# A change to a kernel

A Trainium2 kernel in raw Bass. Each change is traced through the code before it is run; then its result is given, and at the end why.

## The inputs

From the reference program:

~~~python
D_MODEL = 1024
BATCH = 1
SEQ = 512
DEPTH = 2
GRID_W = 64
CTX_LEN = 256
HEAD_DIM = 64
N_GROUPS = 4
GROUP_WIDTH = D_MODEL // N_GROUPS
MIX_WIDTH = N_GROUPS * GROUP_WIDTH
N_HEADS = GROUP_WIDTH // HEAD_DIM
N_KV_HEADS = N_HEADS // 2
KV_WIDTH = N_KV_HEADS * HEAD_DIM
WIN = 128
BLOCK = 128
NA_ROWS = 8
NA_COLS = 16
HGRN_CHUNK = 64
D_FF = 256 * ((8 * D_MODEL // 3 + 255) // 256)
CONV_W = 3
ROPE_BASE = 10000.0
ALPHA = (2 * DEPTH) ** 0.25
BETA = (8 * DEPTH) ** -0.25
EPS = 1e-6
IN_SPLIT = (GROUP_WIDTH, KV_WIDTH, KV_WIDTH,
            GROUP_WIDTH, KV_WIDTH, KV_WIDTH,
            GROUP_WIDTH, GROUP_WIDTH, GROUP_WIDTH, GROUP_WIDTH, GROUP_WIDTH,
            GROUP_WIDTH, GROUP_WIDTH, GROUP_WIDTH)
IN_WIDTH = sum(IN_SPLIT)
kernel_name = 'hybrid_parallel_groups_dit_block'
_drawn_inputs = setup_inputs
def setup_inputs(seed: int = 0) -> dict:
    key = jax.random.key(seed)
    ks = jax.random.split(key, 19)
    f32 = jnp.float32
    nrm = lambda k, shape, s: jax.random.normal(k, shape, f32) * s
    return {
        'x': nrm(ks[0], (BATCH, SEQ, D_MODEL), 1.0),
        'c': nrm(ks[1], (BATCH, D_MODEL), 1.0),
        'ctx': nrm(ks[2], (BATCH, CTX_LEN, D_MODEL), 1.0),
        'c_ctx': nrm(ks[3], (D_MODEL,), 1.0),
        'w_mod': nrm(ks[4], (DEPTH, D_MODEL, 6 * D_MODEL), 0.5 * D_MODEL ** -0.5),
        'b_mod': nrm(ks[5], (DEPTH, 6 * D_MODEL), 0.02),
        'w_in': nrm(ks[6], (DEPTH, D_MODEL, IN_WIDTH), D_MODEL ** -0.5),
        'w_out': nrm(ks[7], (DEPTH, MIX_WIDTH, D_MODEL), BETA * MIX_WIDTH ** -0.5),
        'ln_g': 1.0 + nrm(ks[8], (DEPTH, 2, D_MODEL), 0.02),
        'ln_b': nrm(ks[9], (DEPTH, 2, D_MODEL), 0.02),
        'attn_sink': nrm(ks[10], (DEPTH, N_HEADS), 1.0),
        'qk_norm': 1.0 + nrm(ks[11], (DEPTH, 2, HEAD_DIM), 0.02),
        'hgrn_lb_logits': nrm(ks[12], (2, DEPTH, GROUP_WIDTH), 1.0),
        'hgrn_onorm': 1.0 + nrm(ks[13], (DEPTH, GROUP_WIDTH), 0.02),
        'na_rpb': nrm(ks[14], (DEPTH, N_HEADS, 2 * NA_ROWS - 1, 2 * NA_COLS - 1), 0.1),
        'ffn_w_up': nrm(ks[15], (DEPTH, D_MODEL, 2 * D_FF), D_MODEL ** -0.5),
        'ffn_conv_w': nrm(ks[16], (DEPTH, CONV_W, 2 * D_FF), CONV_W ** -0.5),
        'ffn_conv_b': nrm(ks[17], (DEPTH, 2 * D_FF), 0.02),
        'ffn_w_down': nrm(ks[18], (DEPTH, D_FF, D_MODEL), BETA * D_FF ** -0.5),
    }
def setup_inputs(seed=0):
    import zlib
    import numpy as np
    out = dict(_drawn_inputs(seed))
    spreads = {}
    factors = {'ctx': 6.257,
     'c_ctx': 2.754,
     'b_mod': 5.721,
     'attn_sink': 64.0,
     'qk_norm': 8.0,
     'hgrn_lb_logits': 8.0,
     'hgrn_onorm': 47.695,
     'na_rpb': 64.0,
     'ffn_conv_b': 8.0}
    for name, (base, spread) in spreads.items():
        noise = np.random.default_rng([zlib.crc32(name.encode()), seed]).standard_normal(out[name].shape)
        drawn = base * np.exp(spread * noise) if base else spread * noise
        out[name] = jnp.asarray(drawn.astype(out[name].dtype))
    for name, factor in factors.items():
        out[name] = (out[name] * factor).astype(out[name].dtype)
    return out
~~~

## The kernel

This version passes the check below. Parts that the changes do not touch are left out, as marked.

~~~python
import concourse.bass as bass
from concourse import mybir
from contextlib import ExitStack
import math
D_MODEL, SEQ, CTX, DEPTH = 1024, 512, 256, 2
P = 128
KT = D_MODEL // P
TOK = SEQ + CTX
NLT, NCT = SEQ // P, CTX // P
NT = NLT + NCT
HEADS, HD = 4, 64
D_FF = 256 * ((8 * D_MODEL // 3 + 255) // 256)
# ... lines 13 to 17 left out
LEVELS = 7
GRID_W, NA_ROWS, NA_COLS = 64, 8, 16
BIAS_ROWS = 2 * NA_ROWS - 2
# ... lines 21 to 32 stand in the diff
        return [("feat", b, w) for w in (1, 0) for b in range(2)]
    if s in FEATURE:
        return [("feat", b, w) for w in range(1 + ctx) for b in range(2)]
    return [("tok", p, 0) for p in range(2 + ctx)]
ORDERS = ((QC, GC, IC, QB, KVB, FCF, FCB, QA, KVA, VD, QD, KD),
          (QC, GC, IC, FCF, FCB, QA, KVA, QB, KVB, VD, QD, KD))
PIECES = 4
UNITS = 4 * NT
def mixer_jobs(l):
    whole = lambda s: [(("in", l, s, 0), p) for p in slot_parts(l, s)]
    order = ORDERS[l]
# ... lines 44 to 50 stand in the diff
    if gate == 3:
        mixed += forget[:2]
        early, flow = forget[2:], [p for s in order[gate + 1:] for p in whole(s)]
# ... lines 54 to 59 left out
    for i, (key, part) in enumerate(early):
        jobs.append((key, part, [2 * i // len(early) - 2] * PIECES))
    for key, part in flow:
        steps = [at + span(part) * q / PIECES for q in range(PIECES)]
        jobs.append((key, part, [int(t / total * (UNITS + 1)) for t in steps]))
        at += span(part)
    return mixed, jobs
def weight_splits(l):
# ... lines 68 to 70 left out
    for key, _, at in jobs:
# ... lines 72 to 78 left out
    for at in range(own_slots[-1] + 2, len(order)):
        b, need = begin[at - 1], begin[at]
        for q in range(PIECES):
            i = b + 2 if order[at] == QD else b + 1 + (q // 2 if need >= b + 3 else 0)
# ... lines 83 to 89 stand in the diff
        own, beside = mixer_jobs(l)
        behind, late = weight_splits(l)
        for n, (key, _) in enumerate(own):
            u.append(key)
            if n in behind:
                u.append(("in", l, ORDERS[l][behind[n]], 0))
        for i in range(-2, UNITS + 1):
# ... lines 97 to 103 stand in the diff
                if nxt:
                    u.append(("mod", l + 1, nxt.pop(0), 0))
        assert not nxt
        u += [("down", l, n, g) for n in range(2) for g in range(DN_GROUPS)]
    return u
USES = uses()
STREAM = list(dict.fromkeys(USES))
SLOT_AT = {key: n for n, key in enumerate(STREAM)}
def ring_plan():
    final = {key: n for n, key in enumerate(USES)}
    places = RING + 1
# ... lines 115 to 122 stand in the diff
        holder[place] = n
    return plan
PLAN = ring_plan()
ENTRY = 2 * TOK + 2 * 512
def hybrid_backbone(nc, weights, x, ctx_in, consts, masks, params, bias_d, ln_rows, kept, out):
# ... lines 128 to 132 left out
    def sb(name, cols, dt=f32):
        starts[name] = -(-nc.sbuf_base // 32) * 32
        return stack.enter_context(nc.sbuf_tensor(name, [P, cols], dt))
    def sem(name):
        return stack.enter_context(nc.semaphore(name))
    with stack:
        H = sb("H", NT * D_MODEL)
        X = sb("X", KT * TOK)
        U = sb("U", 21504)
        W = sb("W", 9984)
        WR = sb("WR", RING * SLOT)
        CN = sb("CN", 1024)
        MK = sb("MK", 2 * LEVELS * 64, u8)
# ... lines 146 to 149 left out
        PS = [stack.enter_context(nc.psum_tensor(f"PS{i}", [P, 1024], f32)) for i in range(4)]
# ... lines 151 to 157 left out
        WL = nc.alloc_sbuf_tensor_at("WL", [P, RING * SLOT], f32r, offset=starts["WR"])
        def bank(n, cols=512):
            return PS[n // 2][:, (n % 2) * 512:(n % 2) * 512 + cols]
# ... lines 161 to 183 left out
        mk4 = MK[:, :].rearrange("p (d m t) -> p d m t", d=2, m=LEVELS)
# ... lines 185 to 207 left out
        places = [WR[:, r * SLOT:(r + 1) * SLOT] for r in range(RING)] + [U[:, 3072:3072 + SLOT]]
# ... lines 209 to 221 left out
        def raw_piece(t, l, at, q):
            place = PLAN[SLOT_AT["in", l, ORDERS[l][at], 0]][0]
# ... lines 224 to 240 left out
        AT = [[W[:, 8192 + (2 * d + i) * 256:8192 + (2 * d + i + 1) * 256].rearrange("p (h t) -> p h t", h=2)
               for i in range(2)] for d in range(2)]
        SS = W[:, 9216:9728].rearrange("p (d b v) -> p d b v", d=2, b=2)
        KDT = [W[:, 9728 + i * 128:9728 + (i + 1) * 128] for i in range(2)]
# ... lines 245 to 263 left out
        w_arrived = [sem(f"w_arrived{r}") for r in range(RING + 1)]
# ... lines 265 to 272 left out
        dve_step = sem("dve_step")
# ... lines 274 to 320 left out
        qe = sem("qe")
        ke = sem("ke")
# ... lines 323 to 328 stand in the diff
        o_out = sem("o_out")
        s_new = sem("s_new")
# ... lines 331 to 362 left out
        mac_done = sem("mac_done")
        def has_ctx(l):
            return l + 1 < DEPTH
        def tiles(l):
            return NT if has_ctx(l) else NLT
# ... lines 368 to 380 left out
        n_dve = MOD_FIRST
        for j in jobs:
            if j.kind == "mod":
# ... lines 384 to 398 left out
        for j in jobs:
            if j.kind == "mod":
                fresh.append(MOD_FIRST + n_mac)
                n_mac += 1
                j.mac = n_mac
# ... lines 404 to 441 left out
        for l in range(DEPTH):
            for g in "ABD":
                for t in range(tiles(l)):
                    for p in range(2):
# ... lines 446 to 449 left out
                        elif g == "A":
# ... lines 451 to 454 left out
                        a.keys = list(range(a.lo, a.hi)) + [NLT + c for c in range(NCT)]
# ... lines 456 to 472 left out
        for l in range(DEPTH):
            au = atts_of[l]
            first = n_chunk
            for i in range(len(au) + 2):
# ... lines 477 to 487 left out
                if SCAN_OUT <= i < SCAN_OUT + (4 if has_ctx(l) else 2):
# ... lines 489 to 491 left out
                for part in parts:
                    c = Job()
                    c.a, c.kind, c.lo, c.hi, c.eng = part
                    c.index, c.n = n_chunk, n_chunk - first
# ... lines 496 to 503 left out
                    elif c.kind == "root":
# ... lines 505 to 507 left out
        n_c = n_m = 0
        for key in STREAM:
            if key[0] == "up":
                for half in range(2):
                    u = Job()
                    u.kind, u.l, u.j, u.half, u.key = "up", key[1], key[2], half, key
# ... lines 514 to 524 stand in the diff
                n_m += 1
            else:
                c += 1
            u.done = (c, n_m)
# ... lines 529 to 537 left out
        def ga_before(m):
            return sum(4 if has_ctx(l) else 2 for l, _ in res[:m])
# ... lines 540 to 545 left out
        release = {}
        for i in range(MOD_FIRST):
            release["mod", 0, i, 0] = (mod_prod, i + 1)
        for j in jobs:
            release[j.key] = (mod_prod, MOD_FIRST + j.mac) if j.kind == "mod" else (job_sum, j.sum)
        for u in ups:
# ... lines 552 to 558 stand in the diff
        n_q = n_used = 0
        for m, (l, i) in enumerate(res):
            total = FT if i else KT
            for n in range(2):
                single = KT - 4 if i == 0 else (FT - 2, FT - 6)[n]
                for k in range(total):
# ... lines 565 to 572 left out
                    q.key = ("down" if i else "out", l, n, k // KDN)
                    q.entry = entries[i][q.i % len(entries[i])]
                    q.before = k_tiles[m][q.i - len(entries[i])].done if q.i >= len(entries[i]) else None
                    release[q.key] = (rows_low, q.q + 1)
# ... lines 577 to 579 left out
        for j in jobs:
            if j.kind != "mod":
# ... lines 582 to 590 left out
        def rows_of(q):
            return places[PLAN[SLOT_AT[q.key]][0]][:, (q.k % KDN) * 512:(q.k % KDN) * 512 + 512]
        def before_up(l):
            n = max(n for n in range(SLOT_AT["up", l, 0, 0]) if PLAN[n][0] == 0)
            return release[STREAM[n]]
# ... lines 596 to 599 left out
        def quads_end(l):
            return atts_of[l][-1].quad + 1
        def unit_end(l):
# ... lines 603 to 609 stand in the diff
            return bank(2 + 2 * (u.g % 2) + hh)[:, 0:LEVELS * 64]
        def mod_bank(n):
            return bank(2 + n % 4)
# ... lines 613 to 616 left out
        restored = [tiles(0), NLT, NLT]
        def restored_by(m):
            return sum(restored[:m])
        def turned(u, hh):
            return bank(2 + 2 * (u.g % 2) + hh)[:, LEVELS * 64:LEVELS * 64 + 64]
# ... lines 622 to 625 left out
        def _(sp):
            for dst, src in ((PR[:, 0:1312], params), (CN[:, :], consts), (W[:, 0:2 * LEVELS * 64], masks)):
                sp.dma_start(dst, src).then_inc(consts_in, 16)
            sp.dma_start(h3[:, 0:NLT, :], x.rearrange("(t p) d -> p t d", p=P)).then_inc(h_in, 16)
            for n, key in enumerate(STREAM):
                place, count, before = PLAN[n]
                if before is not None:
# ... lines 633 to 639 stand in the diff
                sp.dma_start(places[place][:, 0:cols], weights[n, :, 0:cols]).then_inc(w_arrived[place], 16)
        @block.tensor
        def _(pe):
            def slot(key):
                place, count, _ = PLAN[SLOT_AT[key]]
                pe.wait_ge(w_arrived[place], 16 * count)
                return places[place]
            def mod_products(n, key):
                wk = slot(key).rearrange("p (k c) -> p k c", k=KT)
                for k in range(KT):
                    rows = slice(32 * (k % 4), 32 * (k % 4) + 32)
                    mm = pe.matmul(mod_bank(n)[rows, 0:256], cond[:, k, :], wk[:, k, :],
                                   start=(k < 4), stop=(k >= 4), tile_position=(0, 32 * (k % 4)))
                mm.then_inc(mod_prod, 1)
            def mod_columns(n):
                pe.wait_ge(mod_copied, n + 1)
                for jj in range(2):
                    mm = pe.matmul(mod_bank(n)[:, 256 + 2 * jj:258 + 2 * jj], modrow[:, n % 4, jj * P:(jj + 1) * P], pick,
# ... lines 658 to 664 stand in the diff
                                       start=True, stop=True)
                mm.then_inc(mod_sum, 1)
# ... lines 667 to 693 left out
            for i in range(MOD_FIRST):
                if i >= 4:
                    pe.wait_ge(mod_done, i - 3)
                mod_products(i, ("mod", 0, i, 0))
                if i >= 1:
                    mod_columns(i - 1)
            mod_columns(MOD_FIRST - 1)
# ... lines 701 to 794 left out
            def hgrn(l):
                us = units_of[l]
# ... lines 797 to 800 left out
                def score_maps(u):
                    par = u.g % 2
                    pe.wait_ge(qe, u.no + 1)
                    pe.wait_ge(zeroed, l + 2)
                    for m in range(LEVELS):
                        w = P >> (m + 1)
                        for hh in range(2):
                            rows = slice(64 * hh, 64 * hh + 64)
# ... lines 809 to 811 left out
                def turn_keys(u):
                    for hh in range(2):
                        rows = slice(64 * hh, 64 * hh + 64)
                        mm = pe.transpose(turned(u, hh), KE[u.g % 2][rows, 7, :], ident[rows, rows])
                    mm.then_inc(kdt, 1)
                def outputs(u):
                    vslice = ci[:, u.t, u.b * P:(u.b + 1) * P]
                    if u.ns >= 1:
                        pe.wait_ge(s_new, u.ns)
                    if u.no >= 1:
                        pe.wait_ge(o_out, u.no)
                    if u.out:
                        ob = bank(6)
                        pe.wait_ge(atd, u.no + 1)
                        if u.step >= 1:
                            prev = [w for w in us if w.d == u.d and w.b == u.b and w.step == u.step - 1][0]
                            pe.wait_ge(s_new, prev.ns + 1)
# ... lines 829 to 836 left out
                    if u.state:
                        pe.wait_ge(kd_in, u.ns + 1)
                        pe.matmul(bank(6)[:, 256:256 + P], KDT[u.ns % 2], vslice, start=True, stop=True).then_inc(kv_sum, 1)
                for i in range(len(us) + 1):
                    if i < len(us):
                        u = us[i]
                        pe.wait_ge(ke, u.g + 1)
                        if i >= 2:
                            if us[i - 2].out:
                                pe.wait_ge(atd, us[i - 2].no + 1)
                            if us[i - 2].state:
                                pe.wait_ge(kd_in, us[i - 2].ns + 1)
# ... lines 849 to 856 left out
            def attention(l):
# ... lines 858 to 862 left out
                pe.wait_ge(atd, unit_end(l)[1])
# ... lines 864 to 939 left out
            def residual_products(m):
# ... lines 941 to 943 left out
                def product(job, t, q):
                    acts, rows = split_parts(q, tiles(l))
# ... lines 946 to 1003 left out
            def ffn_up(l):
                us = ups_of[l]
# ... lines 1006 to 1034 left out
        def _(act):
            steps = [0]
            def step(ins):
                steps[0] += 1
                ins.then_inc(act_step, 1)
                act.wait_ge(act_step, steps[0])
            act.wait_ge(consts_in, 48)
            act.activation(SC[:, 0:16], cvec, ACT.Silu).then_inc(sc_ready, 1)
            act.wait_ge(dve_step, 2)
            act.activation(cexp[:, 8:16], cexp[:, 0:8], ACT.Exp).then_inc(e_lb, 1)
            def copy_mod(n):
# ... lines 1046 to 1048 left out
                act.activation(modrow[:, n % 4, :], mod_bank(n)[:, 0:256], ACT.Copy).then_inc(mod_copied, 1)
            for k in range(0, KT, 2):
                act.wait_ge(tp_lat, k + 1)
                act.activation(vlat[:, k, :], lat_bank(0, k), ACT.Copy).then_inc(x_raw, 1)
            for i in range(MOD_FIRST):
                copy_mod(i)
            def high_weights(l, at, q):
                place, count, _ = PLAN[SLOT_AT["in", l, ORDERS[l][at], 0]]
                if q == 0:
                    act.wait_ge(w_arrived[place], 16 * count)
# ... lines 1059 to 1067 left out
                act.activation(high_piece(l, at, q), raw_piece(WR, l, at, q), ACT.Copy).then_inc(in_high, 1)
            def high_context(l, k):
                act.wait_ge(pc_val, KT * l + k + 1)
                act.activation(xh3[:, k, SEQ:TOK], vctx[:, k, :], ACT.Copy).then_inc(x_ctx, 1)
            def modulate(m):
                l, j0, with_ctx = stages[m]
                if m % 2 == 0:
                    if l > 0:
                        act.wait_ge(acts_low, k_tiles[m - 1][-1].q + 1)
                    for k in range(KT + 1):
                        if k < KT:
# ... lines 1079 to 1081 left out
                            act.activation(xh3[:, k, 0:SEQ], vlat[:, k, :], ACT.Copy).then_inc(x_lat, 1)
                        if l > 0 and k >= 1:
                            high_context(l, k - 1)
                else:
                    for k in range(KT + 1):
                        if k < KT:
                            act.wait_ge(x_val, KT * l + k + 1)
                            act.activation(xh3[:, k, 0:SEQ], xv[:, k % 2, :], ACT.Copy).then_inc(x_high, 1)
                        if with_ctx and k >= 1:
                            act.wait_ge(xc_val, k)
                            act.activation(xh3[:, k - 1, SEQ:TOK], xvc[:, (k - 1) % 2, :], ACT.Copy).then_inc(xc_high, 1)
            def take_projections(l, js):
                dest = {QC: lambda a: cq[:, a, :], FCF: lambda a: cz[0][:, a, :], FCB: lambda a: cz[1][:, a, :],
                        QD: lambda a: qT["D"][:, a, :], KD: lambda a: kT["D"][:, a, :]}
                tok_dest = {IC: ci, GC: cg, VD: vv["D"]}
                for n_j, j in enumerate(js):
                    if j.kind == "mod":
                        copy_mod(MOD_FIRST + j.mac - 1)
                    else:
                        act.wait_ge(job_sum, j.sum)
                        ps3 = bank(j.bank).rearrange("p (i c) -> p i c", i=2)
                        if j.kind == "feat":
                            lo, hi = (0, SEQ) if j.b == 0 else (SEQ, TOK)
                            func, sc = {QC: (ACT.Silu, 1.0), FCF: (ACT.Exp, -1.0), FCB: (ACT.Exp, -1.0)}.get(
                                j.slot, (ACT.Copy, 1.0))
                            ins = act.activation(dest[j.slot](j.a)[:, lo:hi], bank(j.bank)[:, 0:hi - lo], func, scale=sc)
                        elif j.rope:
                            if j.slot in (KVA, KVB):
                                v = vv["A" if j.slot == KVA else "B"]
                                act.activation(v[:, 2 * j.a:2 * j.a + 2, :], ps3[:, :, P:], ACT.Copy)
                            if j.r >= 3:
                                act.wait_ge(roped, j.r - 2)
                            ins = act.activation(raw_of(j), bank(j.bank), ACT.Copy)
                        else:
                            ins = act.activation(tok_dest[j.slot][:, 2 * j.a:2 * j.a + 2, :], ps3,
                                                 ACT.Silu if j.slot == GC else ACT.Copy)
# ... lines 1118 to 1125 left out
                    for q in j.turns:
# ... lines 1127 to 1129 left out
                        cols = slice(q.a * 256, q.a * 256 + 256)
                        if q.slot in (QA, QB):
                            ins = act.activation(qT[grp][:, :, cols], tb.rearrange("p (g t) -> p g t", g=2), ACT.Copy)
                        else:
                            ins = act.activation(kT[grp][:, 0, cols], tb[:, 0:256], ACT.Copy)
                        ins.then_inc(qk_in, 1)
            def hgrn(l):
                us = units_of[l]
                act.preload_act_table_set("natural_log_exp_and_others")
                for i in range(-3, len(us)):
                    if 0 <= i + 3 < len(us):
                        u = us[i + 3]
# ... lines 1142 to 1144 left out
                    if 0 <= i + 2 < len(us):
                        u = us[i + 2]
# ... lines 1147 to 1150 left out
                        if u.g >= 2 and units[u.g - 2].out:
                            act.wait_ge(qe, units[u.g - 2].no + 1)
                        if u.ns >= 4:
                            act.wait_ge(s_new, u.ns - 3)
# ... lines 1155 to 1164 left out
                            act.activation(E[:, 1:8, :], E[:, 1:8, :], ACT.Exp, scale=-1.0)
                        act.activation(DEC[:, u.g % 4:u.g % 4 + 1], cb[:, last:last + 1], ACT.Exp)
# ... lines 1167 to 1172 stand in the diff
                act.wait_ge(s_new, unit_end(l)[2])
                act.wait_ge(atd, unit_end(l)[1])
# ... lines 1175 to 1182 left out
            def attention(l):
                au = atts_of[l]
                for i in range(len(au) + 2):
                    for c in chunks_at[l, i]:
# ... lines 1187 to 1193 left out
                        elif c.kind == "scan":
# ... lines 1195 to 1199 left out
                        act.activation(dst, bank(4 + c.n % 3)[:, 0:(c.hi - c.lo) * P], ACT.Copy).then_inc(pt_act, 1)
# ... lines 1201 to 1213 left out
            def high_part(u):
# ... lines 1215 to 1218 left out
                act.activation(ws5[:, u.c % 2, 0], half_slot(u), ACT.Copy).then_inc(w_high, 1)
            def gates(m):
                l, i = res[m]
                def take_gates(v):
                    for hf in range(2):
                        act.wait_ge(ga_sum, ga_before(m) + 2 * v + hf + 1)
                        act.activation(gav[:, v, hf * 512:(hf + 1) * 512], bank(2 + hf), ACT.Copy).then_inc(ga_in, 1)
# ... lines 1226 to 1232 left out
                for q in k_tiles[m]:
# ... lines 1234 to 1239 left out
                    if q.i == 4 and has_ctx(l):
# ... lines 1241 to 1243 left out
                    if q.before:
                        act.wait_ge(*q.before)
                    if i == 1:
                        act.wait_ge(hid_ready, FT * l + q.k + 1)
                    acts, rows = split_parts(q, tiles(l))
                    act.activation(acts[0], (x3, g3)[i][:, q.k, 0:tiles(l) * P], ACT.Copy).then_inc(tile_high, 1)
                    act.activation(rows[0], rows_of(q), ACT.Copy).then_inc(tile_high, 1)
# ... lines 1251 to 1254 left out
                for t in range(tiles(l)):
                    b = bnb[:, t, :]
                    if m < 3:
                        act.wait_ge(rstd_ready, tiles_before[m] + t + 1)
                        step(act.activation(b[:, 15:16], b[:, 12:13], ACT.Copy, scale=b[:, 14:15]))
                        step(act.activation(b[:, 15:16], b[:, 15:16], ACT.Copy, scale=-1.0))
# ... lines 1261 to 1265 left out
            def ffn(l):
                n = TOK if has_ctx(l) else SEQ
# ... lines 1268 to 1273 left out
                real = [u for u in ups_of[l] if u.kind == "up"]
                for n_u, u in enumerate(real):
# ... lines 1276 to 1281 left out
                    act.activation(dst[:, 0:n], PS[u.pos][:, 0:n], ACT.Identity, bias=convp[:, l, 3, jj:jj + 1],
# ... lines 1283 to 1302 left out
        def _(dve):
            steps = [0]
            def mark(ins):
                steps[0] += 1
                ins.then_inc(dve_step, 1)
            def step(ins):
                mark(ins)
                dve.wait_ge(dve_step, steps[0])
# ... lines 1311 to 1333 left out
            step(dve.memset(sel[64:P, 1:2], 1.0))
            dve.memset(mhalf, -0.5).then_inc(halves, 1)
# ... lines 1336 to 1342 stand in the diff
                    for v in range(2):
                        acc = macc_of(mac)[:, v, :]
# ... lines 1345 to 1350 left out
                    if k < KT - 1:
                        dve.wait_ge(dve_step, steps[0])
                ins.then_inc(mac_done, 1)
            step(dve.tensor_copy(MK[:, :], W[:, 0:2 * LEVELS * 64]))
            def mod_out(l, i, src):
                b = bmod[:, l, 2 * i:2 * i + 2].unsqueeze(2).broadcast_to([P, 2, 2])
                o = mod3[:, l, 2 * i:2 * i + 2, :]
                s3 = src[:, 0:4].rearrange("p (j v) -> p j v", j=2)
                if 4 <= i < 8 or 16 <= i < 20:
                    step(dve.tensor_tensor(o, s3, b, ALU.add))
                    dve.tensor_scalar(o, o, 1.0, None, ALU.add).then_inc(mod_done, 1)
                else:
                    dve.tensor_tensor(o, s3, b, ALU.add).then_inc(mod_done, 1)
# ... lines 1364 to 1366 left out
            for i in range(MOD_FIRST):
                dve.wait_ge(mod_sum, i + 1)
                mod_out(0, i, mod_bank(i)[:, 256:260])
# ... lines 1370 to 1383 left out
            def modulate(m):
# ... lines 1385 to 1387 left out
                if m == 0:
                    dve.wait_ge(mod_done, MOD_FIRST)
# ... lines 1390 to 1455 left out
            def rotate(j):
# ... lines 1457 to 1466 left out
                if j.slot in (QB, KVB):
# ... lines 1468 to 1477 left out
                    for i in range(2):
# ... lines 1479 to 1481 left out
                        elif i == 0:
# ... lines 1483 to 1487 left out
                elif j.a * 2 >= NLT:
# ... lines 1489 to 1504 left out
                dve.wait_ge(dve_step, steps[0])
# ... lines 1506 to 1509 left out
            def project(l):
                pending = []
                for j in own_of[l]:
                    if j.kind == "mod":
# ... lines 1514 to 1520 stand in the diff
                        rotate(pending.pop())
                    if j.rope:
# ... lines 1523 to 1540 left out
            def hgrn(l):
                us = units_of[l]
# ... lines 1543 to 1545 left out
                for i in range(-2, len(us) + 1):
                    if 0 <= i + 2 < len(us):
                        u = us[i + 2]
                        E, cb, ln = EX[u.g % 2], CB[u.g % 2], YB[u.g % 2]
                        dve.wait_ge(lnr, u.g + 1)
                        if u.g >= 2:
# ... lines 1552 to 1554 left out
                            if units[u.g - 2].out:
                                dve.wait_ge(qe, units[u.g - 2].no + 1)
                        r = slice(None, None, 1 - 2 * u.d)
# ... lines 1558 to 1561 left out
                        else:
                            step(scan)
                            for m in range(ACT_LEVELS, LEVELS):
# ... lines 1565 to 1571 left out
                    nxt = us[i + 1] if 0 <= i + 1 < len(us) and us[i + 1].out else None
                    cur = us[i] if 0 <= i < len(us) and us[i].out else None
                    if nxt:
                        u = nxt
                        dve.wait_ge(expd, u.g + 1)
                        if u.no >= 2:
                            dve.wait_ge(o_sum, u.no - 1)
# ... lines 1579 to 1596 stand in the diff
                        if i >= 1 and m >= 2:
                            u = us[i - 1]
                            if u.out and m == 2:
                                dve.wait_ge(o_sum, u.no + 1)
                                if u.state:
                                    dve.wait_ge(kv_sum, u.ns + 1)
                                if u.no:
                                    dve.wait_ge(o_out, u.no)
# ... lines 1605 to 1614 stand in the diff
                                                               bank(6)[:, P + hh:P + hh + 1], base, ALU.mult, ALU.add)
                                if hh == 1:
                                    ins.then_inc(o_out, 1)
                            elif u.state and m >= 5:
                                hh = m - 5
                                if hh == 0:
                                    dve.wait_ge(kv_sum, u.ns + 1)
                                    if u.ns >= 1:
                                        dve.wait_ge(s_new, u.ns)
                                rows, cols = slice(64 * hh, 64 * hh + 64), slice(64 * hh, 64 * hh + 64)
                                s = SS[rows, u.d, u.b, cols]
                                ins = dve.scalar_tensor_tensor(s, s, DEC[rows, u.g % 4:u.g % 4 + 1], bank(6)[rows, 256 + 64 * hh:320 + 64 * hh],
# ... lines 1627 to 1635 stand in the diff
                            msk = mk4[:, u.d, m, :].rearrange("p (n t) -> p n t", t=w).unsqueeze(1)
                            ins = dve.copy_predicated(dst, msk.broadcast_to([P, 2, 64 // w, w]), src)
# ... lines 1638 to 1644 stand in the diff
                    for j in beside.get((l, i - 1), []):
                        if j.rope:
                            if waiting:
# ... lines 1648 to 1653 left out
            def scan_out(l, part):
# ... lines 1655 to 1661 left out
                elif part < 4:
# ... lines 1663 to 1666 left out
                elif part < 6:
# ... lines 1668 to 1672 left out
                elif part < 8:
# ... lines 1674 to 1677 left out
            def attention(l):
# ... lines 1679 to 1695 left out
                def scores(a):
# ... lines 1697 to 1704 left out
                    if a.nl == 0 or a.grp == "B":
                        dve.wait_ge(sc_sum, a.s_ctx)
                        for hh in range(2):
                            ins = dve.tensor_tensor_reduce(pb[hh], PS[hh][:, 512 - a.nl:512 + CTX], zeros(cols), -SCALE,
# ... lines 1709 to 1712 left out
                    for hh in range(2):
                        if a.grp == "A":
                            at0 = P * (1 - (a.t - a.lo))
                            add = amask[:, at0:at0 + a.nl]
# ... lines 1717 to 1719 left out
                        dve.tensor_tensor_reduce(pb[hh][:, 0:a.nl], PS[hh][:, 512 - a.nl:512], add, -SCALE, init[hh],
# ... lines 1721 to 1752 left out
            def residual(m):
# ... lines 1754 to 1769 left out
                for n in range(2):
                    low_parts(k_tiles[m][:ahead] if n == 0 else k_tiles[m][ahead:])
                    for t in range(nt):
# ... lines 1773 to 1793 left out
                        if n == 1:
                            dve.wait_ge(dve_step, steps[0])
# ... lines 1796 to 1801 left out
            def ffn(l):
# ... lines 1803 to 1807 left out
                for u in ups_of[l]:
# ... lines 1809 to 1812 left out
                    if u.kind == "mod":
                        dve.wait_ge(mod_sum, MOD_FIRST + u.mac)
# ... lines 1815 to 1825 left out
                    dve.wait_ge(dve_step, steps[0])
# ... lines 1827 to 1841 left out
        def _(pool):
            steps = [0]
            def step(ins):
                steps[0] += 1
                ins.then_inc(pool_step, 1)
                pool.wait_ge(pool_step, steps[0])
# ... lines 1848 to 1859 left out
            def hgrn(l):
                us = units_of[l]
# ... lines 1862 to 1871 left out
                for i in range(-3, len(us)):
# ... lines 1873 to 1885 left out
                    if 0 <= i + 1 < len(us):
# ... lines 1887 to 1889 left out
                        if u.g >= 2:
                            w = units[u.g - 2]
                            if w.out:
                                pool.wait_ge(maps, w.no + 1)
                            if w.state:
                                pool.wait_ge(kdt, w.ns + 1)
                        if u.g >= 4 and units[u.g - 4].out:
                            pool.wait_ge(o_sum, units[u.g - 4].no + 1)
# ... lines 1898 to 1954 left out
            def restore(m, t):
                if t == 0:
                    pool.wait_ge(ln_in, 16 * (m + 1))
                    if m == 1:
                        pool.wait_ge(h_in, 80)
                    else:
                        pool.wait_ge(tp_lat, KT * (m + 2))
                        if m < 2:
                            pool.wait_ge(tp_ctx, ctx_before[m + 2])
                if m == 1:
                    row = h3[:, t, :].rearrange("p (k c) -> p k c", c=CTX)
                    gain, offset = lnp_mixer[:, 0:4, :], lnp_mixer[:, 4:8, :]
                else:
                    row = h3[:, t, :]
                    gain, offset = lnp_of(m)[:, 0:1024], lnp_of(m)[:, 1024:2048]
                pool.tensor_tensor(row, row, gain, ALU.mult).then_inc(h_scaled, 1)
                pool.wait_ge(h_scaled, restored_by(m) + t + 1)
                pool.tensor_tensor(row, row, offset, ALU.add).then_inc(h_ready, 1)
            def gated(l):
                n = TOK if has_ctx(l) else SEQ
                m = 2 * l + 1
                for k in range(KT + 1):
# ... lines 1977 to 1980 left out
                    if has_ctx(l) and k >= 1:
# ... lines 1982 to 1984 left out
                real = [u for u in ups_of[l] if u.kind == "up"]
                for j in range(FT):
                    jg = FT * l + j
                    for u in real[2 * j + 4:2 * j + 6] if j else real[2:6]:
                        low_part(u)
# ... lines 1990 to 1997 stand in the diff
                if l > 0:
                    for t in range(restored[2 * l - 1]):
                        restore(2 * l - 1, t)
# ... lines 2001 to 2003 left out
def constants():
# ... lines 2005 to 2014 left out
    rows = lambda a: a.reshape(NLT, P, HD).transpose(1, 0, 2).reshape(P, -1)
    i, j = np.arange(P)[:, None], np.arange(P)[None, :]
    am = np.concatenate([np.where(j >= i, 0, NEG), np.zeros((P, P)), np.where(j <= i, 0, NEG)], 1)
    cn = np.concatenate([np.eye(P), rows(c), rows(s), am], 1).astype(f)
    mk = np.zeros((P, 2, LEVELS, 64), f)
    for m in range(LEVELS):
# ... lines 2021 to 2026 left out
def kernel(x, c, ctx, c_ctx, w_mod, b_mod, w_in, w_out, ln_g, ln_b, attn_sink, qk_norm, hgrn_lb_logits,
# ... lines 2028 to 2034 left out
    heads = [0, 2, 1, 3, 4, 6, 5, 7] + list(range(8, 16))
    w_out_heads = w_out.reshape(DEPTH, 16, HD, D_MODEL)[:, heads].reshape(DEPTH, D_MODEL, D_MODEL)
    weights = np.zeros((len(STREAM), P, SLOT), f)
    for n, (kind, l, i, g) in enumerate(STREAM):
        if kind == "up":
            w = w_up[l].reshape(KT, P, 2, FT, P)[:, :, :, i, :].transpose(1, 0, 2, 3)
        elif kind in ("mod", "in"):
            w = (w_mod if kind == "mod" else w_in)[l][:, i * 256:(i + 1) * 256].reshape(KT, P, 256).transpose(1, 0, 2)
# ... lines 2043 to 2078 left out
~~~

## The check

Each version is built for the chip and then run in the instruction-level simulator with its race detector on. The run must end, and the outputs must be finite and agree with the reference within bounds. A version can fail by a data race, a semaphore race, a deadlock, NaN or inf, wrong values, a read of memory that it has not written, or a refusal by the build. The simulator fills memory that was never written with NaN and refuses most reads of bytes that still belong to an earlier tile.

## Change 1, to the kernel above

~~~diff
--- before.py
+++ after.py
@@ -21,12 +21,14 @@
 SLOT = 2048
 RING = 3
 ACT_LEVELS = 2
+COARSE = 2
 KDN = 4
 DN_GROUPS = -(-FT // KDN)
 QA, KVA, QB, KVB, QC, IC, FCF, FCB, GC, QD, KD, VD = range(12)
 FEATURE = (QC, FCF, FCB, QD, KD)
 LATENT_ONLY = (QA, QB, QC, GC, QD)
 MOD_FIRST = 8
+EARLY = 5
 def slot_parts(l, s):
     ctx = l + 1 < DEPTH or s not in LATENT_ONLY
     if s in (FCF, FCB):
@@ -44,7 +46,7 @@
     gate = order.index(FCF)
     own = [p for s in order[:gate] for p in whole(s)]
     forget = whole(FCF)
-    extra = [(("mod", 0, i, 0), ("mod", i, 0)) for i in range(MOD_FIRST, 24)] if l == 0 else []
+    extra = [(("mod", n // 24, n % 24, 0), ("mod", n, 0)) for n in range(MOD_FIRST, 24 + EARLY)] if l == 0 else []
     mixed, n = own[:1], len(own) - 1
     for k, part in enumerate(own[1:]):
         mixed += [part] + extra[k * len(extra) // n:(k + 1) * len(extra) // n]
@@ -83,7 +85,7 @@
             late.setdefault(i, []).append((at, q))
     return behind, late
 def mods_behind(j):
-    return 0 if j == 0 else 2 if j < 4 else 1
+    return int(0 < j <= 24 - EARLY)
 def uses():
     u = [("mod", 0, i, 0) for i in range(MOD_FIRST)]
     for l in range(DEPTH):
@@ -97,7 +99,7 @@
             u += [("in", l, ORDERS[l][at], 0) for at, _ in late.get(i, [])]
             u += [key for key, _, at in beside if i in at]
         u += [("out", l, n, g) for n in range(2) for g in range(KT // KDN)]
-        nxt = list(range(24)) if l + 1 < DEPTH else []
+        nxt = list(range(EARLY, 24)) if l + 1 < DEPTH else []
         for j in range(FT):
             u.append(("up", l, j, 0))
             for _ in range(mods_behind(j)):
@@ -115,8 +117,9 @@
     holder, count, plan = [None] * places, [0] * places, []
     for n, key in enumerate(STREAM):
         kind, l = key[:2]
-        inner = kind in ("up", "down") or l > 0 and (kind == "mod" or key == ("in", l, QC, 0))
-        free = range(1 if inner else 0, places if kind == "mod" and l == 0 else RING)
+        first = kind == "mod" and (l == 0 or key[2] < EARLY)
+        inner = kind in ("up", "down") or l > 0 and (kind == "mod" and not first or key == ("in", l, QC, 0))
+        free = range(1 if inner else 0, places if first else RING)
         place = min(free, key=lambda p: -1 if holder[p] is None else final[STREAM[holder[p]]])
         count[place] += 1
         plan.append((place, count[place], holder[place]))
@@ -323,6 +326,7 @@
         maps = sem("maps")
         kdt = sem("kdt")
         kd_in = sem("kd_in")
+        fine = sem("fine")
         atd = sem("atd")
         o_sum = sem("o_sum")
         kv_sum = sem("kv_sum")
@@ -514,11 +518,11 @@
                     u.c = n_c
                     n_c += 1
                     ups.append(u)
-            elif key[0] == "mod" and key[1] > 0:
+            elif key[0] == "mod" and key[1] > 0 and key[2] >= EARLY:
                 u = Job()
                 u.kind, u.l, u.j, u.key = "mod", key[1] - 1, key[2], key
                 ups.append(u)
-        n_m = 24
+        n_m = 24 + EARLY
         c = 0
         for u in ups:
             if u.kind == "mod":
@@ -552,7 +556,7 @@
             if u.kind == "mod":
                 n_mac += 1
                 u.mac = n_mac
-                release[u.key] = (mac_done, u.mac - (24 - MOD_FIRST))
+                release[u.key] = (mac_done, u.mac - (24 + EARLY - MOD_FIRST))
             else:
                 release[u.key] = (w_low, u.c + 1)
         k_tiles = [[] for _ in res]
@@ -603,7 +607,7 @@
             us = [u for u in units if u.l <= l]
             return len(us), sum(u.out for u in us), sum(u.state for u in us)
         def mods_done(l):
-            return 24 * (l + 1)
+            return 24 * (l + 1) + (EARLY if has_ctx(l) else 0)
         def half_slot(u):
             return places[PLAN[SLOT_AT[u.key]][0]].rearrange("p (k h c) -> p k h c", k=KT, h=2)[:, :, u.half, :]
         def maps_of(u, hh):
@@ -633,7 +637,7 @@
                     sp.wait_ge(*release[STREAM[before]])
                 if n == 4:
                     sp.dma_start(h3[:, NLT:NT, :], ctx_in.rearrange("(t p) d -> p t d", p=P)).then_inc(h_in, 16)
-                if place == 0 and key[1] > 0 and STREAM[before][1] < key[1]:
+                if place == 0 and key[0] == "in" and key[1] > 0 and STREAM[before][1] < key[1]:
                     sp.wait_ge(acc_sum, 2 * tiles_before[2 * key[1]])
                 half = key[0] == "down" and key[3] == DN_GROUPS - 1 and FT % KDN
                 cols = (FT % KDN) * 512 if half else SLOT
@@ -658,7 +662,7 @@
                                    start=True, stop=True)
                 mm.then_inc(mod_sum, 1)
             def mod_sums(mac, out4):
-                pe.wait_ge(mac_done, mac - (24 - MOD_FIRST))
+                pe.wait_ge(mac_done, mac - (24 + EARLY - MOD_FIRST))
                 for jj in range(2):
                     for v in range(2):
                         mm = pe.matmul(out4[:, 2 * jj + v:2 * jj + v + 1], macc_of(mac)[:, v, jj * P:(jj + 1) * P], ones,
@@ -1167,6 +1171,26 @@
                         act.activation(E[:, 8, :], cb, ACT.Exp, bias=cb[:, last:last + 1], scale=-1.0).then_inc(expd, 1)
                     for at, q in splits[l][1].get(i, []):
                         high_weights(l, at, q)
+                    if i >= 0:
+                        u = us[i]
+                        if u.out:
+                            act.wait_ge(fine, u.no + 1)
+                        if u.state:
+                            act.wait_ge(kdt, u.ns + 1)
+                            if u.ns >= 2:
+                                act.wait_ge(kv_sum, u.ns - 1)
+                            both = PS[1 + u.g % 2].rearrange("p (h c) -> p h c", h=2)[:, :, LEVELS * 64:LEVELS * 64 + 64]
+                            act.activation(KDT[u.ns % 2].rearrange("p (h c) -> p h c", h=2), both, ACT.Copy).then_inc(kd_in, 1)
+                        if u.out:
+                            maps4 = PS[1 + u.g % 2].rearrange("p (h m c) -> p h m c", h=2, c=64)
+                            for m in range(COARSE):
+                                w = P >> (m + 1)
+                                for n in range(64 // w):
+                                    rows = slice(2 * n * w + u.d * w, 2 * n * w + u.d * w + w)
+                                    at0 = 2 * n * w + (1 - u.d) * w
+                                    ins = act.activation(AT[u.d][u.no % 2][rows, :, at0:at0 + w],
+                                                         maps4[rows, :, m, n * w:(n + 1) * w], ACT.Copy)
+                            ins.then_inc(atd, 1)
                 for i in (len(us) - 1, len(us)):
                     take_projections(l, beside[l, i])
                 act.wait_ge(o_out, unit_end(l)[1])
@@ -1336,7 +1360,7 @@
             def mod_macs(key, mac):
                 place, count, _ = PLAN[SLOT_AT[key]]
                 wk = places[place].rearrange("p (k c) -> p k c", k=KT)
-                if mac >= 3:
+                if mac - (24 + EARLY - MOD_FIRST) >= 3:
                     dve.wait_ge(mod_sum, MOD_FIRST + mac - 2)
                 dve.wait_ge(w_arrived[place], 16 * count)
                 for k in range(KT):
@@ -1514,7 +1538,7 @@
                         continue
                     for n in j.mods:
                         dve.wait_ge(mod_sum, n + 1)
-                        mod_out(0, n, mod_bank(n)[:, 256:260])
+                        mod_out(n // 24, n % 24, mod_bank(n)[:, 256:260])
                     if j.is_e:
                         forget(j)
                     if pending:
@@ -1579,18 +1603,13 @@
                         dve.tensor_tensor(QE[u.g % 2].rearrange("p (e t) -> p e t", e=8), EX[u.g % 2][:, 0:8, :],
                                           cq[:, u.b, u.t * P:(u.t + 1) * P].unsqueeze(1).broadcast_to([P, 8, P]),
                                           ALU.mult).then_inc(qe, 1)
-                    if 0 <= i < len(us) and us[i].state:
-                        u = us[i]
-                        dve.wait_ge(kdt, u.ns + 1)
-                        if u.ns >= 2:
-                            dve.wait_ge(kv_sum, u.ns - 1)
-                        both = PS[1 + u.g % 2].rearrange("p (h c) -> p h c", h=2)[:, :, LEVELS * 64:LEVELS * 64 + 64]
-                        dve.tensor_copy(KDT[u.ns % 2].rearrange("p (h c) -> p h c", h=2), both).then_inc(kd_in, 1)
                     if cur:
                         u = cur
                         if u.no >= 2:
                             dve.wait_ge(o_sum, u.no - 1)
                         dve.wait_ge(maps, u.no + 1)
+                        if u.state:
+                            dve.wait_ge(kdt, u.ns + 1)
                         maps4 = PS[1 + u.g % 2].rearrange("p (h m c) -> p h m c", h=2, c=64)
                     for m in range(LEVELS):
                         w = P >> (m + 1)
@@ -1605,10 +1624,11 @@
                                 if u.d == 1:
                                     mark(dve.tensor_tensor(cz[0][:, u.b, u.t * P:(u.t + 1) * P], bank(6)[:, 0:P],
                                                            cz[0][:, u.b, u.t * P:(u.t + 1) * P], ALU.add))
-                                    if not cur:
-                                        dve.wait_ge(dve_step, steps[0])
+                                    added = steps[0]
                             elif u.out and m in (3, 4):
                                 hh = m - 3
+                                if u.d == 1:
+                                    dve.wait_ge(dve_step, added)
                                 o = cz[0][:, u.b, u.t * P + 64 * hh:u.t * P + 64 * hh + 64]
                                 base = o if u.d else bank(6)[:, 64 * hh:64 * hh + 64]
                                 ins = dve.scalar_tensor_tensor(o, ci[:, u.t, u.b * P + 64 * hh:u.b * P + 64 * hh + 64],
@@ -1627,9 +1647,9 @@
                                                                ALU.mult, ALU.add)
                                 if hh == 1:
                                     ins.then_inc(s_new, 1)
-                        if cur:
+                        if cur and m >= COARSE:
                             u = cur
-                            if m >= 1:
+                            if m > COARSE:
                                 dve.wait_ge(dve_step, steps[0])
                             dst = AT[u.d][u.no % 2].rearrange("p h (n f t) -> p h n f t", f=2, t=w)[:, :, :, 1 - u.d, :]
                             src = maps4[:, :, m, :].rearrange("p h (n t) -> p h n t", t=w)
@@ -1638,7 +1658,7 @@
                             if m < LEVELS - 1:
                                 mark(ins)
                             else:
-                                ins.then_inc(atd, 1)
+                                ins.then_inc(fine, 1)
                     for j in waiting:
                         rotate(j)
                     waiting = []
@@ -1990,8 +2010,8 @@
                     pool.wait_ge(gate_ready, jg + 1)
                     pool.wait_ge(conv_done, 2 * jg + 2)
                     pool.tensor_tensor(g3[:, j, 0:n], sl[jg % 2][:, 0:n], vt[jg % 2][:, 0:n], ALU.mult).then_inc(hid_ready, 1)
-                    if j < restored[2 * l]:
-                        restore(2 * l, j)
+                    if 0 <= j - 8 < restored[2 * l]:
+                        restore(2 * l, j - 8)
             for l in range(DEPTH):
                 hgrn(l)
                 scale_bias(l)
~~~

### Trace

1. Hunks in order:
   - Constants `COARSE = 2` and `EARLY = 5`.
   - `extra` now runs n = 8..28, with keys `("mod", n // 24, n % 24, 0)`.
   - `mods_behind`, and `nxt = range(EARLY, 24)`.
   - `ring_plan`: `first` and `inner`.
   - New semaphore `fine`.
   - `ups` filter, `n_m = 24 + EARLY`, the `mac` offsets, `mods_done`.
   - SP's place-0 wait gains `key[0] == "in"`.
   - ACT gains the `KDT` copy and the two coarse `AT` levels, taking over `kd_in` and `atd`.
   - DVE's `mod_macs` guard, and `mod_out(n // 24, n % 24, ...)`.
   - DVE's `hgrn` loses the `KDT` copy, gains a `kdt` wait and `added`, starts masked copies at m = 2, and ends in `fine`.
   - Pool's `restore` moves to `j - 8`.

2. Mod counts. D_FF = 2816, so FT = 22. `extra` has 21 entries. `nxt` has 19, and `int(0 < j <= 19)` gives 19 over j = 1..19, so `assert not nxt` holds. Project mods take `mac` 1..21, and ffn mods take 22..40. `mods_done(0)` = 29 = 8 + 21, and `mods_done(1)` = 48 = 29 + 19. These agree.

3. Offsets: 24 + 5 - 8 = 21. The first ffn mod has mac 22, so `mod_sums` waits `mac_done` ≥ 1; the last waits 19, which equals the total increments. `release` uses the same number. DVE's guard starts at mac 24 and waits `mod_sum` ≥ 30, which is the sum of mac 22 (8 + 22 = 30). Is mac 22 or 23 unguarded? The old guard would have waited for 28 or 29, sums that belong to project mods, whose path uses `modrow` and not `macc_of`. The reuse distance of two is kept.

4. Early layer-1 values: `mod_out(1, 0..4, mod_bank(n)[:, 256:260])` for n = 24..28, after `mod_sum` ≥ n + 1. The index i = 4 takes the `4 <= i < 8` branch, as a layer-1 ffn mod would. Banks go by `n % 4` on both PE and DVE. Which job collects which `j.mods` is in left-out lines; the printed consumer handles both layers.

5. Ring. Early mods get `range(0, 4)`. Could an early layer-1 mod in place 0 spoil SP's test `STREAM[before][1] < key[1]`? Early mods sit inside layer 0's own projections, with layer 0's remaining "in" and "out" keys streaming after them through places 0..2. The last holder of place 0 before layer 1 is therefore a layer-0 key, and the first layer-1 "in" there still waits on `acc_sum`. The new `key[0] == "in"` would keep an early mod in place 0, which also has key[1] = 1, from waiting on a far later `acc_sum`; without it such a mod would stall the stream. `before_up(0)` also finds a later place-0 entry. Place 3 is still held only by mods that come before the forget projections, as earlier.

6. Coarse levels, values. DVE's destination is columns `2nw + (1-d)w`, source columns `n*w..`. For m = 0, w = 64: d = 0 gives rows 0..63 to columns 64..127; d = 1 gives rows 64..127 to columns 0..63. For m = 1, w = 32, n = 0, 1: d = 0 rows 0 and 64, columns 32 and 96; d = 1 rows 32 and 96, columns 0 and 64. These are the causal blocks (key half on partitions, query half on columns). Partition starts are 0, 32, 64 or 96. The mask-building lines are partly left out, but the geometry fits them. ACT reads fp32 PSUM and writes SBUF, which the Trainium skill's PSUM page allows.

7. Do the masked copies and the ACT copies overlap in `AT`? DVE's m = 2..6 destinations span all partitions, so they touch the coarse bytes under a false mask. ACT first does `act.wait_ge(fine, u.no + 1)`, incremented on m = 6, and each masked copy after m = 2 waits on the earlier mark. Ordered.

8. Reuse of `AT[d][no % 2]`: DVE waits `o_sum` ≥ no - 1, so unit no - 2 was multiplied out by PE, which had waited `atd`, which follows ACT's writes. ACT inherits this through `fine`. Zeroing reaches it via `zeroed`, then `maps`, then `fine`. `KDT`: ACT waits `kv_sum` ≥ ns - 1 before rewriting it.

9. PSUM banks. Unit g uses banks 2 + 2(g % 2) and the next. DVE reads them after `maps` and, for a state unit, `kdt`, so PE is not transposing into them; ACT reads after `fine`, hence after DVE. For a state unit without output, ACT waits `kdt`. PE rewrites them for unit i after `atd` and `kd_in` of unit i - 2, both incremented after ACT's reads; the skill says ScalarE's queue is strict FIFO. Meanwhile DVE works on the other parity. No collision.

10. Deadlock. DVE trip i needs `lnr` of us[i+2] and `expd` of us[i+1], both from ACT trip i - 1, the second issued before ACT's new wait there. It needs `o_sum` of us[i-1], from `atd` in ACT trip i - 1, whose `fine` came from DVE trip i - 1. ACT trip i needs `scan` of us[i+2], the start of DVE trip i; `qe` of us[i], DVE trip i - 1; `s_new` of about us[i-2], DVE trip i - 1. Nothing in DVE trip i before `fine` needs ACT trip i. First trips, i = -3..-1, skip the new block. The last, i = len(us) - 1, serves the last unit, and DVE's trip len(us) then finds `o_sum`. `high_weights` precedes the new block, but its arrival depends on earlier jobs' releases, not on the current `atd`. Beside jobs on PE follow the previous unit's outputs, also earlier. The left-out ACT lines are where the projections sit; nothing printed closes a cycle.

11. DVE read after write for d = 1: the add at m = 2 is marked, and `added = steps[0]` is set before the masked copy's mark. At m = 3 and 4, `dve.wait_ge(dve_step, added)` precedes the read of `cz[0]`. It is set whenever m = 3 runs with d = 1, `cur` or not. This replaces the wait formerly supplied by the masked copy at m = 2, which came after its add. Closed.

12. `restore(2l, j - 8)`: layer 0 runs j = 8..13 for six tiles and layer 1 runs j = 8..11 for four; both are under 22. `restored_by` counts stay in order, and the waits inside are for earlier work. It only delays `h_ready`.

13. Weighing. No printed line leaves an access unordered or a count wrong. The riskiest new access is ACT's coarse write into `AT` beside DVE's masked copies and PE's read; `act.wait_ge(fine, u.no + 1)` and the moved `atd` close it. What remains is in left-out lines: collection of mods, and ACT's projection placement. The forecast is a pass.

Verdict before the run: it passes the check (chance of passing: 82 in 100).

### Result

The version passed the check. It also gave the right result on a Trainium2 chip.

## Why change 1 passed

A near version failed with a data race:

~~~text
PsumBankConflict: PSUM bank conflict (core 0): DVE READ(PS1) and the earlier PE WRITE(PS1) both use PSUM bank 2, partitions 0-31, and nothing orders them: the earlier instruction is PE instruction #1235 and engine DVE is only synchronized with PE instructions through #1234.
Prior Instruction I-1840 :  PE Matmult out=[dt.float32@PS1_set+448:[[1024, 128], [1, 64]]] in=[dt.float32@CN_set:[[1024, 64], [1, 64]], dt.float32@W_set+5248:[[9984, 64], [1, 128]]] start_tensor_calc=True stop_tensor_calc=True is_transpose=True tile_size=(64, 128) tile_position=(0, 0) 
[cut]
~~~

From that version to this one:

~~~diff
--- before.py
+++ after.py
@@ -1609,4 +1609,6 @@
                             dve.wait_ge(o_sum, u.no - 1)
                         dve.wait_ge(maps, u.no + 1)
+                        if u.state:
+                            dve.wait_ge(kdt, u.ns + 1)
                         maps4 = PS[1 + u.g % 2].rearrange("p (h m c) -> p h m c", h=2, c=64)
                     for m in range(LEVELS):
@@ -1623,8 +1625,9 @@
                                     mark(dve.tensor_tensor(cz[0][:, u.b, u.t * P:(u.t + 1) * P], bank(6)[:, 0:P],
                                                            cz[0][:, u.b, u.t * P:(u.t + 1) * P], ALU.add))
-                                    if not cur:
-                                        dve.wait_ge(dve_step, steps[0])
+                                    added = steps[0]
                             elif u.out and m in (3, 4):
                                 hh = m - 3
+                                if u.d == 1:
+                                    dve.wait_ge(dve_step, added)
                                 o = cz[0][:, u.b, u.t * P + 64 * hh:u.t * P + 64 * hh + 64]
                                 base = o if u.d else bank(6)[:, 64 * hh:64 * hh + 64]
~~~

The change moves the `KDT` copy from DVE to ACT, and with it goes DVE's own `dve.wait_ge(kdt, u.ns + 1)`. DVE's masked copies still read `maps4` out of `PS[1 + u.g % 2]`, and PE's `turn_keys` transposes write columns 448 onward (`LEVELS * 64`) of the same banks after the score maps. `maps` alone covers the maps, not the transposes behind them. The line that keeps it right is the re-added `if u.state: dve.wait_ge(kdt, u.ns + 1)` before `maps4`; `kdt` is incremented on the last transpose.

The near version lacked it. Its message names DVE reading PS1 bank 2 against the PE transpose at `PS1_set+448`, with DVE synchronized only one PE instruction short. Deciding rule, from the message and the Trainium skill's PSUM page: two engines on one bank and quadrant must be ordered even at different columns. In the kernel before the change, the removed block's wait stood ahead of the copies.

The near version also lacked the `added` wait. There the base add at m = 2 and the update at m = 3 had lost the masked copy's `dve_step` wait between them when `cur` was set, because the loop now first waits at m = 3 after that update. Its run stopped on the bank conflict, so that second gap is not run.

The trace in hindsight. The forecast was right. Step 9 decided it, naming "for a state unit, `kdt`" as what keeps PE's transposes out of DVE's reads; step 11 closed the `added` read after write. Step 13 ranked the ACT writes into `AT` as riskiest, though the near failure lay in the bank that step 9 covers. Step 12's counts hold: six restores at j = 8..13, four at 8..11. Steps 4 and 10 rested partly on left-out lines (the collection of mods, ACT's projections), and step 6 partly on unprinted mask lines; the pass settles these for the simulator, and the stated correct chip run supports them there.

To carry over. When a block moves to another engine, list the waits it carried and check whether later instructions on the old engine relied on them, including for other columns of the same PSUM bank.
